# A change to a kernel

A Trainium2 kernel in Tile. Each change is traced through the code before it is run; then its result is given, and at the end why.

## The reference

~~~python
import jax, jax.numpy as jnp
from jax import lax
import numpy as np
D_MODEL = 1024
BATCH = 1
SEQ = 256
DEPTH = 1
DEC_BATCH = 1
DEC_SEQ = 1024
PAST_LEN = 128
N_GROUPS = 4
D_POOL = D_MODEL
D_CONV = D_MODEL
D_FNET = D_MODEL
G_POOL = D_POOL // N_GROUPS
G_FNET = D_FNET // N_GROUPS
POOL_WINDOWS = (2, 4, 8, 16)
CONV_WIDTH = 31
CONV_PAD = CONV_WIDTH // 2
D_FF = 4 * D_MODEL
D_PLE = 256
N_BRANCH = 3
D_IN = D_POOL + 2 * D_CONV + D_FNET + N_BRANCH * D_MODEL
SPLITS = (D_POOL, D_POOL + 2 * D_CONV, D_POOL + 2 * D_CONV + D_FNET)
EPS = 1e-6
kernel_name = "hybrid_pool_conv_fourier_encoder"
def rmsnorm(x, g):
    xf = x.astype(jnp.float32)
    y = xf * lax.rsqrt(jnp.mean(xf * xf, axis=-1, keepdims=True) + EPS)
    return (y * g.astype(jnp.float32)).astype(x.dtype)
def layernorm(x, g, b):
    xf = x.astype(jnp.float32)
    mu = jnp.mean(xf, axis=-1, keepdims=True)
    xc = xf - mu
    var = jnp.mean(xc * xc, axis=-1, keepdims=True)
    y = xc * lax.rsqrt(var + EPS) * g.astype(jnp.float32) + b.astype(jnp.float32)
    return y.astype(x.dtype)
def pool_mixer(u, w, scale):
    B, S, _ = u.shape
    uf = u.astype(jnp.float32).reshape(B, S, N_GROUPS, G_POOL)
    c = jnp.concatenate([jnp.zeros((B, 1, N_GROUPS, G_POOL), jnp.float32),
                         jnp.cumsum(uf, axis=1)], axis=1)
    t = np.arange(S)
    means = []
    for gi, win in enumerate(POOL_WINDOWS):
        lo = np.maximum(t - win // 2, 0)
        hi = np.minimum(t + win // 2 - 1, S - 1)
        cnt = (hi - lo + 1).astype(np.float32)
        cg = c[:, :, gi, :]
        means.append((cg[:, hi + 1] - cg[:, lo]) / jnp.asarray(cnt)[None, :, None])
    pooled = (jnp.stack(means, axis=2) - uf).astype(u.dtype)
    y = jnp.einsum('bsgc,gcd->bsgd', pooled, w).reshape(B, S, D_MODEL)
    return y * scale
def conv_mixer(u2, conv_w, conv_b, ln_g, ln_b, w_out):
    a, g = jnp.split(u2, 2, axis=-1)
    v = a * jax.nn.sigmoid(g)
    v = lax.conv_general_dilated(v, conv_w[:, None, :], window_strides=(1,),
                                 padding=[(CONV_PAD, CONV_PAD)],
                                 dimension_numbers=('NWC', 'WIO', 'NWC'),
                                 feature_group_count=D_CONV) + conv_b
    v = jax.nn.silu(layernorm(v, ln_g, ln_b))
    return v @ w_out
def fnet_mixer(u, w):
    B, S, _ = u.shape
    uf = u.astype(jnp.float32).reshape(B, S, N_GROUPS, G_FNET)
    f = jnp.fft.fft2(uf, axes=(1, 3), norm='ortho').real.astype(u.dtype)
    return jnp.einsum('bsgc,gcd->bsgd', f, w).reshape(B, S, D_MODEL)
def trunk(x, p, norm_mix_g, w_in, b_gate, pool_w, pool_scale, conv_w, conv_b,
          conv_ln_g, conv_ln_b, conv_out_w, fnet_w, w_o, norm_ff_g, w_ff1, w_ff2,
          norm_ple_g, w_ple_gate, w_ple_proj, final_norm_g):
    h = x
    B, S, _ = x.shape
    for i in range(DEPTH):
        xn = rmsnorm(h, norm_mix_g[i])
        z = xn @ w_in[i]
        u_pool, u_conv, u_fnet, gate_pre = jnp.split(z, SPLITS, axis=-1)
        gates = jax.nn.sigmoid(gate_pre + b_gate[i]).reshape(B, S, N_BRANCH, D_MODEL)
        y_a = pool_mixer(u_pool, pool_w[i], pool_scale[i])
        y_b = conv_mixer(u_conv, conv_w[i], conv_b[i], conv_ln_g[i], conv_ln_b[i], conv_out_w[i])
        y_c = fnet_mixer(u_fnet, fnet_w[i])
        merged = gates[:, :, 0] * y_a + gates[:, :, 1] * y_b + gates[:, :, 2] * y_c
        h = h + merged @ w_o[i]
        hf = rmsnorm(h, norm_ff_g[i]) @ w_ff1[i]
        h = h + jnp.square(jax.nn.relu(hf)) @ w_ff2[i]
        pg = jax.nn.sigmoid(rmsnorm(h, norm_ple_g[i]) @ w_ple_gate[i])
        h = h + (p[i] @ w_ple_proj[i]) * pg
    return rmsnorm(h, final_norm_g)
def setup_inputs(seed: int = 0) -> dict:
    key = jax.random.key(seed)
    ks = jax.random.split(key, 24)
    def nrm(k, shape, scale):
        return jax.random.normal(k, shape, jnp.float32) * scale
    def gain(k, shape):
        return 1.0 + 0.02 * jax.random.normal(k, shape, jnp.float32)
    L, D = DEPTH, D_MODEL
    return {
        "x_prompt": nrm(ks[0], (BATCH, SEQ, D), 1.0),
        "x_sample": nrm(ks[1], (DEC_BATCH, DEC_SEQ, D), 1.0),
        "p_prompt": nrm(ks[2], (DEPTH, BATCH, SEQ, D_PLE), 1.0),
        "p_sample": nrm(ks[3], (DEPTH, DEC_BATCH, DEC_SEQ, D_PLE), 1.0),
        "norm_mix_g": gain(ks[4], (L, D)),
        "w_in": nrm(ks[5], (L, D, D_IN), D ** -0.5),
        "b_gate": nrm(ks[6], (L, N_BRANCH * D), 0.02),
        "pool_w": nrm(ks[7], (L, N_GROUPS, G_POOL, G_POOL), G_POOL ** -0.5),
        "pool_scale": gain(ks[8], (L, D)),
        "conv_w": nrm(ks[9], (L, CONV_WIDTH, D_CONV), CONV_WIDTH ** -0.5),
        "conv_b": nrm(ks[10], (L, D_CONV), 0.02),
        "conv_ln_g": gain(ks[11], (L, D_CONV)),
        "conv_ln_b": nrm(ks[12], (L, D_CONV), 0.02),
        "conv_out_w": nrm(ks[13], (L, D_CONV, D), D_CONV ** -0.5),
        "fnet_w": nrm(ks[14], (L, N_GROUPS, G_FNET, G_FNET), G_FNET ** -0.5),
        "w_o": nrm(ks[15], (L, D, D), D ** -0.5),
        "norm_ff_g": gain(ks[16], (L, D)),
        "w_ff1": nrm(ks[17], (L, D, D_FF), D ** -0.5),
        "w_ff2": nrm(ks[18], (L, D_FF, D), D_FF ** -0.5),
        "norm_ple_g": gain(ks[19], (L, D)),
        "w_ple_gate": nrm(ks[20], (L, D, D), D ** -0.5),
        "w_ple_proj": nrm(ks[21], (L, D_PLE, D), D_PLE ** -0.5),
        "final_norm_g": gain(ks[22], (D,)),
    }
def reference(x_prompt, x_sample, p_prompt, p_sample, norm_mix_g, w_in, b_gate, pool_w,
              pool_scale, conv_w, conv_b, conv_ln_g, conv_ln_b, conv_out_w, fnet_w, w_o,
              norm_ff_g, w_ff1, w_ff2, norm_ple_g, w_ple_gate, w_ple_proj, final_norm_g):
    y_prompt = trunk(x_prompt, p_prompt, norm_mix_g, w_in, b_gate, pool_w, pool_scale, conv_w,
                     conv_b, conv_ln_g, conv_ln_b, conv_out_w, fnet_w, w_o, norm_ff_g, w_ff1,
                     w_ff2, norm_ple_g, w_ple_gate, w_ple_proj, final_norm_g)
    y_sample = trunk(x_sample, p_sample, norm_mix_g, w_in, b_gate, pool_w, pool_scale, conv_w,
                     conv_b, conv_ln_g, conv_ln_b, conv_out_w, fnet_w, w_o, norm_ff_g, w_ff1,
                     w_ff2, norm_ple_g, w_ple_gate, w_ple_proj, final_norm_g)
    return (y_prompt, y_sample)
_first_inputs = setup_inputs
def setup_inputs(seed=0):
    import zlib
    import numpy as np
    out = dict(_first_inputs(seed))
    spreads = {}
    factors = {'norm_mix_g': 4.44,
     'b_gate': 8.0,
     'pool_scale': 63.68,
     'conv_b': 39.118,
     'conv_ln_g': 200.0,
     'conv_ln_b': 200.0,
     'norm_ff_g': 13.89,
     'norm_ple_g': 200.0,
     'final_norm_g': 22.523,
     'w_ple_gate': 25.136,
     'p_prompt': 8.0,
     'p_sample': 8.0,
     'w_ple_proj': 8.0}
    for name, (base, spread) in spreads.items():
        noise = np.random.default_rng([zlib.crc32(name.encode()), seed]).standard_normal(out[name].shape)
        drawn = base * np.exp(spread * noise) if base else spread * noise
        out[name] = __import__('jax').numpy.asarray(drawn.astype(out[name].dtype))
    for name, factor in factors.items():
        out[name] = (out[name] * factor).astype(out[name].dtype)
    return out
_narrow_inputs = setup_inputs
def setup_inputs(seed=0):
    out = dict(_narrow_inputs(seed))
    wider = {'conv_ln_g': 4.23,
     'conv_ln_b': 4.32,
     'fnet_w': 3.9,
     'norm_ple_g': 4.55,
     'final_norm_g': 3.19}
    for name, times in wider.items():
        mean = out[name].mean()
        out[name] = (mean + times * (out[name] - mean)).astype(out[name].dtype)
    return out
_drawn_inputs = setup_inputs
def setup_inputs(seed=0):
    import zlib
    import numpy as np
    out = dict(_drawn_inputs(seed))
    spreads = {}
    factors = {}
    for name, (base, spread) in spreads.items():
        noise = np.random.default_rng([zlib.crc32(name.encode()), seed]).standard_normal(out[name].shape)
        drawn = base * np.exp(spread * noise) if base else spread * noise
        out[name] = __import__('jax').numpy.asarray(drawn.astype(out[name].dtype))
    for name, factor in factors.items():
        out[name] = (out[name] * factor).astype(out[name].dtype)
    return out
~~~

## The kernel

This version passes the check below. Parts that the changes do not touch are left out, as marked.

~~~python
from collections import deque
import numpy as np
import concourse.bass as bass
import concourse.tile as tile
from concourse import mybir
F32 = mybir.dt.float32
F32R = mybir.dt.float32r
AF = mybir.ActivationFunctionType
ALU = mybir.AluOpType
P = 128
KT = 8
S = 1024
R = 256
T = S + R
SLOT = 1288
WIDE = 1328
GAP = 15
TAPS = 31
CW = S + GAP + R
NB = ((0, 512), (512, 512), (1024, 256))
EW, OW = 642, 638
EPS = 1e-6
V_GMIX, V_GFF, V_GPLE, V_GFIN, V_BG, V_PS, V_CB, V_LG, V_LB, V_CWT = 0, 8, 16, 24, 32, 56, 64, 72, 80, 88
NV = V_CWT + KT * TAPS
NEDGE = 4 * 40
NCONST = NV + P + 10 + 1 + NEDGE
class Weights:
    def __init__(self, nc, pool, units):
        self.nc, self.pool, self.units = nc, pool, units
        self.raw, self.split = {}, {}
        self.loaded = self.prepared = self.at = 0
    def load(self, upto):
        while self.loaded < min(upto, len(self.units)):
            i = self.loaded
            self.raw[i] = self.pool.tile([P, 1024], F32, tag="wr", bufs=2, name=f"wr{i}")
            self.nc.sync.dma_start(out=self.raw[i], in_=self.units[i][1])
            self.loaded += 1
    def load_into(self, tiles):
        for t in tiles:
            self.nc.sync.dma_start(out=t[:, :1024], in_=self.units[self.loaded][1])
            self.raw[self.loaded] = t[:, :1024]
            self.loaded += 1
    def prepare(self, upto):
        nc = self.nc
        while self.prepared < min(upto, len(self.units)):
            i = self.prepared
            self.load(i + 1)
            raw = self.raw.pop(i)
            eng = self.units[i][0]
            hi = self.pool.tile([P, 1024], F32R, tag="wh", bufs=3, name=f"wh{i}")
            lo = self.pool.tile([P, 1024], F32R, tag="wl", bufs=3, name=f"wl{i}")
            if eng in "dq":
                nc.vector.tensor_copy(out=hi, in_=raw)
            else:
                nc.scalar.activation(out=hi, in_=raw, func=AF.Copy)
            (nc.gpsimd if eng in "pq" else nc.vector).tensor_tensor(
                out=lo, in0=raw, in1=hi[:, :].bitcast(F32), op=ALU.subtract)
            self.split[i] = (hi, lo)
            self.prepared += 1
    def next(self, ahead=2, loads=3):
        i = self.at
        self.at += 1
        self.prepare(i + 1 + ahead)
        self.load(i + loads + ahead)
        return self.split.pop(i)
def trunk_tile(tc, nc, a):
    from contextlib import ExitStack
    with ExitStack() as ctx:
        _trunk(ctx, tc, nc, a)
def _trunk(ctx, tc, nc, a):
    cp = ctx.enter_context(tc.tile_pool(name="const", bufs=1))
    wp = ctx.enter_context(tc.tile_pool(name="wts", bufs=2))
    bp = ctx.enter_context(tc.tile_pool(name="big", bufs=1))
    dp = ctx.enter_context(tc.tile_pool(name="spill", bufs=1, space=bass.MemoryType.DRAM))
    pm = ctx.enter_context(tc.tile_pool(name="pm", bufs=2, space=bass.MemoryType.PSUM))
    pq = ctx.enter_context(tc.tile_pool(name="pq", bufs=2, space=bass.MemoryType.PSUM))
    ctx.enter_context(tc.manual_schedule(engines={mybir.EngineType.SP}))
    dve, act, pe, pool, sp = nc.vector, nc.scalar, nc.tensor, nc.gpsimd, nc.sync
    BUFS = dict(R=16, F=8, v=2, c=2, q=2, s=3)
    count = [0]
    def slot(tag, dt=F32, name="x"):
        count[0] += 1
        cols = WIDE if tag in "vc" else SLOT
        return bp.tile([P, cols], dt, tag=tag, bufs=BUFS[tag], name=f"{name}{count[0]}")
    def spill(cols, name):
        count[0] += 1
        return dp.tile([P, cols], F32, tag=f"{name}{count[0]}", name=f"d_{name}{count[0]}")
    def mm_psum():
        count[0] += 1
        return pm.tile([P, 1536], F32, tag="mm", name=f"mm{count[0]}")
    def sm_psum():
        count[0] += 1
        return pq.tile([P, 512], F32, tag="sm", name=f"sm{count[0]}")
    def f32(ap):
        return ap.bitcast(F32)
    cst = cp.tile([P, NCONST], F32, name="cst")
# ... lines 97 to 104 left out
    mean_col = cp.tile([P, 1], F32, name="mean_col")
    dve.memset(mean_col, 1.0 / 1024.0)
    def vec(base, i):
        return cst[:, base + i:base + i + 1]
    bg = deque()
    def pump(budget):
        while bg and budget > 0:
            try:
                budget -= next(bg[0])
            except StopIteration:
                bg.popleft()
    def drain():
        pump(1e9)
    def passes(ps, w, x, wc, xo, blocks, first, last):
        (wh, wl), (xh, xl) = w, x
        for n, (ww, xx) in enumerate(((wh, xh), (wh, xl), (wl, xh))):
            for po, xb, size in blocks:
                ins = pe.matmul(ps[:, po:po + size], ww[:, wc:wc + P], xx[:, xo + xb:xo + xb + size],
                                start=first and n == 0, stop=last and n == 2)
        return ins
    TB = tuple((b, b, n) for b, n in NB)
    def mtile(ps, w, xs, wcs, blocks=TB, xo=0, first=True, last=True):
        for j, (x, wc) in enumerate(zip(xs, wcs)):
            passes(ps, w, x, wc, xo, blocks, first and j == 0, last and j == len(xs) - 1)
    def split(src, tag, name, cols=T, lo_tag=None, eng=dve):
        hi = slot(tag, dt=F32R, name=name + "h")
        lo = slot(lo_tag or tag, dt=F32R, name=name + "l")
        act.activation(out=hi[:, :cols], in_=src[:, :cols], func=AF.Copy)
        eng.tensor_tensor(out=lo[:, :cols], in0=src[:, :cols], in1=f32(hi[:, :cols]), op=ALU.subtract)
        return hi, lo
    def token_rsqrt(ss, lo=0, hi=T):
        n = (hi - lo) // P
        pc = sm_psum()
        for j in range(n):
            pe.matmul(pc[:, j:j + 1], ss[:, lo + j * P:lo + (j + 1) * P], ones_col, start=True, stop=True)
        count[0] += 1
        c = cp.tile([P, 10], F32, tag="cmp", bufs=2, name=f"cmp{count[0]}")
        r = cp.tile([P, 10], F32, tag="cmr", bufs=2, name=f"cmr{count[0]}")
        dve.tensor_scalar(out=c[:, :n], in0=pc[:, :n], scalar1=1.0 / 1024.0, scalar2=EPS,
                          op0=ALU.mult, op1=ALU.add)
        pool.tensor_tensor(out=r[:, :n], in0=c[:, :n], in1=mhalf[:, :n], op=ALU.pow)
        return r
    def token_rows(r, dst, lo=0, hi=T, by_dma=True):
        n = (hi - lo) // P
        if by_dma:
            ps = sm_psum()
            pe.matmul(ps[:n, :P], r[:, :n], ident, start=True, stop=True)
            count[0] += 1
            rt = cp.tile([10, P], F32, tag="cmt", bufs=1, name=f"cmt{count[0]}")
            act.activation(out=rt[:n, :], in_=ps[:n, :P], func=AF.Copy)
            d = dp.tile([1, T], F32, tag=f"rt{count[0]}", name=f"d_rt{count[0]}")
            sp.dma_start(out=d[:, lo:hi].rearrange("o (j p) -> (o j) p", p=P), in_=rt[:n, :])
            sp.dma_start(out=dst[:, lo:hi], in_=d[:, lo:hi].to_broadcast([P, hi - lo]))
            return
        for j0 in range(0, n, 4):
            ps = sm_psum()
            m = min(4, n - j0)
            for j in range(m):
                pe.matmul(ps[:, j * P:(j + 1) * P], r[:, j0 + j:j0 + j + 1].to_broadcast([P, P]), ident,
                          start=True, stop=True)
            act.activation(out=dst[:, lo + j0 * P:lo + (j0 + m) * P], in_=ps[:, :m * P], func=AF.Copy)
    def token_stat(ss, dst, by_dma=True):
        token_rows(token_rsqrt(ss), dst, by_dma=by_dma)
    def stat_steps(ss, dst, k0, k1):
        r = []
        return {k0: lambda: r.append(token_rsqrt(ss)), k1: lambda: token_rows(r[0], dst)}
    w_in = a["w_in"]
    folded = [spill(1024, "wf") for _ in range(8)]
    pool_in = [spill(2048, "wp") for _ in range(4)]
    w_fold = a["w_fold"]
    units = [("d", a["w_proj"][0]), ("d", a["w_proj"][1]), ("d", a["w_fnet"][0]), ("d", w_fold[6]), ("p", w_fold[7])]
    units += [("d", a["w_fnet"][1])] + [("p", w_fold[i]) for i in (4, 5, 2, 3, 0, 1)]
    units += [("p", pool_in[g][:, n * 1024:(n + 1) * 1024]) for g in (3, 2, 1, 0) for n in (1, 0)]
    units += [("a", w_in[24]), ("a", w_in[25])]
    units += [("a", folded[g]) for g in range(4)]
    units += [("a", a["w_sp"])]
    units += [("a", folded[4 + g]) for g in range(4)]
    for i in range(8):
        units += [("p", w_in[8 + i]), ("p", w_in[i])]
        if i < 7:
            units += [("p", w_in[26 + 2 * i]), ("p", w_in[27 + 2 * i])]
    units += [("p", w_in[40 + i]) for i in range(8)]
    units += [("d", a["w_conv"][i]) for i in range(8)]
    units += [("d", a["w_o"][i]) for i in range(8)]
    for j in range(8):
        units += [("d", a["w_ff1"][4 * j + i]) for i in range(4)]
        units += [("d", a["w_ff2"][4 * j + i]) for i in range(4)]
    units += [("q", a["w_gate"][i]) for i in range(8)] + [("p", a["w_gate"][i]) for i in range(5)]
    def row_tile(name):
        count[0] += 1
        return cp.tile([P, T], F32, tag="rb", bufs=1, name=f"{name}_{count[0]}")
    W = Weights(nc, wp, units)
    K8 = [k * P for k in range(KT)]
    pt = []
    for k in range(2):
        t = slot("q", name="pT")
        sp.dma_start(out=t[:, :T], in_=a["pT"][k])
        pt.append(t)
        W.load(k + 1)
    F = []
    for k in range(KT):
        t = slot("F", name="xT")
        sp.dma_start(out=t[:, :T], in_=a["xT"][k])
        F.append(t)
    sp.dma_start(out=cst, in_=a["cst"])
    W.load(3)
    rb = row_tile("rb")
    proj_d = spill(8 * T, "proj")
    ph, mw_d, X = [], [], []
    ss = slot("c", name="ss")
    def square(k):
        if k == 0:
            act.activation(out=ss[:, :T], in_=F[k][:, :T], func=AF.Square)
        else:
            sq = slot("v", name="sq")
            act.activation(out=sq[:, :T], in_=F[k][:, :T], func=AF.Square)
            dve.tensor_tensor(out=ss[:, :T], in0=ss[:, :T], in1=sq[:, :T], op=ALU.add)
    def proj(ps, w, i, k):
        passes(ps, w, ph[k], k * 512 + (i % 4) * P, 0, TB, k == 0, k == 1)
    def proj_out(i, ps):
        st = slot("R" if i < 5 else "s", name="prj")
        act.activation(out=st[:, :T], in_=ps[:, :T], func=AF.Copy)
        pool.dma_start(out=proj_d[:, i * T:(i + 1) * T], in_=st[:, :T])
    def channel_map(g, w, pm_, ps_):
        b = (g % 2) * 512
        for h in range(2):
            for k in range(2):
                co = h * 256 + k * P
                for n, (cw, ww) in enumerate(((co, w[0]), (co, w[1]), (co + 512, w[0]))):
                    pe.matmul(pm_[:, h * 256:(h + 1) * 256], ct[:, cw:cw + P], ww[:, b + k * 256:b + (k + 1) * 256],
                              start=k == 0 and n == 0, stop=k == 1 and n == 2)
        for k in range(2):
            for n in range(2):
                pe.matmul(ps_, ct[:, 1027 - g:1027 - g + P], w[n][:, b + k * 256:b + (k + 1) * 256],
                          start=k == 0 and n == 0, stop=k == 1 and n == 1)
        return pm_, ps_
    def channel_map_out(g, pm_, ps_):
        t = slot("cv"[g % 2], dt=F32R, name="mw")
        for src, h, l, n in ((pm_[:, :512], t[:, :512], t[:, 512:1024], 512),
                             (ps_[:4], mid[0][:4, g * 256:(g + 1) * 256], mid[1][:4, g * 256:(g + 1) * 256], 256)):
            act.activation(out=h, in_=src, func=AF.Copy)
            dve.tensor_tensor(out=l, in0=src, in1=f32(h), op=ALU.subtract)
        md = spill(1024, "mw")
        act.dma_start(out=md, in_=f32(t[:, :1024]))
        mw_d.append(md)
    def xn_scale(k):
        dve.scalar_tensor_tensor(out=F[k][:, :T], in0=F[k][:, :T], scalar=vec(V_GMIX, k), in1=rb,
                                 op0=ALU.mult, op1=ALU.mult)
    def pool_raw(b):
        t = slot("s", name="wpr")
        sp.dma_start(out=t[:, :1024], in_=a["w_pool"][b])
        return t
    def pool_split(raw, eng):
        hi, lo = slot("R", dt=F32R, name="wph"), slot("R", dt=F32R, name="wpl")
        if eng is dve:
            dve.tensor_copy(out=hi[:, :1024], in_=raw[:, :1024])
        else:
            act.activation(out=hi[:, :1024], in_=raw[:, :1024], func=AF.Copy)
        eng.tensor_tensor(out=lo[:, :1024], in0=raw[:, :1024], in1=f32(hi[:, :1024]), op=ALU.subtract)
        return hi, lo
    def fold_step(g, h, eng):
        w, m = W.next(0, 3), wp[g // 2]
        ps = mm_psum()
        b = (g % 2) * 512
        for k in range(4):
            for c in range(2):
                for n, (x, y) in enumerate(((0, 0), (0, 1), (1, 0))):
                    pe.matmul(ps[:, k * 256:(k + 1) * 256], w[x][:, c * 512 + k * P:c * 512 + (k + 1) * P],
                              m[y][:, b + c * 256:b + (c + 1) * 256], start=c == 0 and n == 0, stop=c == 1 and n == 2)
        st = slot("s", name="wf")
        out = st[:, :1024].rearrange("p (n k j) -> p k n j", n=2, k=4)
        src = ps[:, :1024].rearrange("p (k n j) -> p k n j", n=2, k=4)
        if eng is dve:
            dve.tensor_copy(out=out, in_=src)
        else:
            act.activation(out=out, in_=src, func=AF.Copy)
        pool.dma_start(out=pool_in[g].rearrange("p (n x) -> p n x", n=2)[:, :, h * 512:(h + 1) * 512],
                       in_=st[:, :1024].rearrange("p (n x) -> p n x", n=2))
    def map_step(g, w):
        channel_map_out(g, *channel_map(g, w, sm_psum(), sm_psum()[:, :256]))
    xnh = []
    def xn_hi(k):
        hi = slot("R", dt=F32R, name="xnh")
        xnh.append(hi)
        return act.activation(out=hi[:, :T], in_=F[k][:, :T], func=AF.Copy)
    def xn_lo(k, eng=dve):
        lo = slot("R", dt=F32R, name="xnl")
        ins = eng.tensor_tensor(out=lo[:, :T], in0=F[k][:, :T], in1=f32(xnh[k][:, :T]), op=ALU.subtract)
        X.append((xnh[k], lo))
        return ins
    E = mybir.EngineType
    with tc.manual_schedule(engines={E.PE, E.DVE, E.Activation}):
        for k in range(2):
            hi, lo = slot("R", dt=F32R, name="ph"), slot("R", dt=F32R, name="pl")
            act.activation(out=hi[:, :T], in_=pt[k][:, :T], func=AF.Copy)
            if k == 0:
                W.prepare(1)
            dve.tensor_tensor(out=lo[:, :T], in0=pt[k][:, :T], in1=f32(hi[:, :T]), op=ALU.subtract)
            ph.append((hi, lo))
        W.prepare(2)
        w = W.next(0, 1)
        pss = [mm_psum(), mm_psum()]
        for k in range(2):
            (wh, wl), (xh, xl) = w, ph[k]
            three = (wh, xh), (wl, xh), (wh, xl)
            for j, n in ((j, n) for j in range(3) for n in range(2)) if k == 0 else (
                    (j, n) for n in range(2) for j in range(3)):
                    ww, xx = three[j]
                    wc = k * 512 + n * P
                    for po, xb, size in TB:
                        pe.matmul(pss[n][:, po:po + size], ww[:, wc:wc + P], xx[:, xb:xb + size],
                                  start=k == 0 and j == 0, stop=k == 1 and j == 2)
        square(0)
        square(1)
        proj_out(0, pss[0])
        square(2)
        proj_out(1, pss[1])
        square(3)
        ct = slot("R", dt=F32R, name="ct")
        pool.dma_start(out=ct[:, :1156], in_=a["dft"][5][:, :1156])
        def proj_tile(i):
            ps = mm_psum()
            proj(ps, w, i, 0)
            proj(ps, w, i, 1)
            return ps
        proj_out(2, proj_tile(2))
        square(4)
        square(5)
        proj_out(3, proj_tile(3))
        wpr = pool_raw(1)
        w = W.next(0, 2)
        ps = proj_tile(4)
        square(6)
        square(7)
        proj_out(4, ps)
        W.prepare(3)
        W.load(4)
        ps = proj_tile(5)
        r = token_rsqrt(ss)
        proj_out(5, ps)
        wp = {1: pool_split(wpr, dve)}
        W.prepare(4)
        W.load(5)
        ps = proj_tile(6)
        token_rows(r, rb)
        proj_out(6, ps)
        ps = proj_tile(7)
        proj_out(7, ps)
        W.prepare(5)
        mid = [slot("q", dt=F32R, name="mid") for _ in range(2)]
        wf = W.next(0, 3)
        map_step(0, wf)
        fold_step(3, 0, act)
        map_step(1, wf)
        W.prepare(6)
        wpr = pool_raw(0)
        xn_scale(0)
        xn_hi(0)
        xn_scale(1)
        fold_step(3, 1, dve)
        xn_lo(0)
        wf = W.next(0, 3)
        W.prepare(7)
        map_step(2, wf)
        xn_hi(1)
        fold_step(2, 0, act)
        W.prepare(8)
        wp[0] = pool_split(wpr, pool)
        xn_scale(2)
        map_step(3, wf)
        xn_hi(2)
        xn_lo(1)
        fold_step(2, 1, dve)
        W.prepare(9)
        xn_scale(3)
        xn_hi(3)
        xn_lo(2)
        fold_step(1, 0, act)
        W.prepare(10)
        xn_scale(4)
        xn_lo(3, pool)
        xn_hi(4)
        fold_step(1, 1, dve)
        W.prepare(11)
        xn_lo(4)
        xn_scale(5)
        xn_hi(5)
        fold_step(0, 0, act)
        W.prepare(12)
        xn_lo(5)
        xn_scale(6)
        xn_hi(6)
        fold_step(0, 1, act)
        W.prepare(13)
        xn_lo(6)
        xn_scale(7)
        last = xn_hi(7), xn_lo(7)
        wu = [W.next(0, 2), W.next(0, 3)]
        pss_u = [mm_psum(), mm_psum()]
        for k in range(10):
            for n in range(2):
                j = k - 2 * n
                if 0 <= j < KT:
                    passes(pss_u[n], wu[n], X[j], K8[j], 0, TB, j == 0, j == KT - 1)
    msp_d = dp.tile([12, 1024], F32, tag="msp", name="d_msp")
    for n, t in enumerate((mid[0], mid[1], mid[0])):
        act.dma_start(out=msp_d[4 * n:4 * n + 4, :], in_=f32(t[:4, :1024]))
    def fold(k):
        x = F[k]
        t = slot("s", name="fold")
        act.activation(out=t[:, 0:513:512], in_=x[:, 0:513:512], func=AF.Copy)
        dve.tensor_tensor(out=t[:, 1:512], in0=x[:, 1:512], in1=x[:, 1023:512:-1], op=ALU.add)
        yield .62
        dve.tensor_tensor(out=t[:, 513:1024], in0=x[:, 1:512], in1=x[:, 1023:512:-1], op=ALU.subtract)
        yield .62
        dve.tensor_tensor(out=x[:, 513:640], in0=x[:, 1025:1152], in1=x[:, 1279:1152:-1], op=ALU.add)
        dve.tensor_tensor(out=x[:, 642:769], in0=x[:, 1025:1152], in1=x[:, 1279:1152:-1], op=ALU.subtract)
        act.activation(out=x[:, 512:642:129], in_=x[:, 1024:1153:128], func=AF.Copy)
        act.activation(out=x[:, 640:641], in_=t[:, 256:257], func=AF.Copy)
        yield .4
        dve.tensor_tensor(out=x[:, 0:256], in0=t[:, 0:256], in1=t[:, 512:256:-1], op=ALU.add)
        dve.tensor_tensor(out=x[:, 256:512], in0=t[:, 0:256], in1=t[:, 512:256:-1], op=ALU.subtract)
        yield .67
        dve.tensor_tensor(out=x[:, 769:1024], in0=t[:, 513:768], in1=t[:, 1023:768:-1], op=ALU.subtract)
        dve.tensor_tensor(out=x[:, 1024:1280], in0=t[:, 513:769], in1=t[:, 1023:767:-1], op=ALU.add)
        yield .67
    pooled_d = [None] * 8
    def pooled(i, u):
        win = 1 + i // 2
        e = edge[:, (win - 1) * 40:win * 40]
        s, lo, hi = u, 0, 1304
        bufs = [slot("c", name="w1"), slot("c", name="w2")]
        for n in range(win):
            h = (0, 1, 2, 4)[n]
            d = bufs[n % 2]
            if n == 0:
                lo += 1
# ... lines 442 to 447 left out
        for c0, c1, e0 in ((8, 16, 0), (1024, 1048, 8), (1288, 1296, 32)):
            dve.tensor_tensor(out=s[:, c0:c1], in0=s[:, c0:c1], in1=e[:, e0:e0 + c1 - c0], op=ALU.mult)
        r = bufs[win % 2]
        for c0, n, o0 in ((8, S, 0), (1040, R, S)):
            dve.scalar_tensor_tensor(out=r[:, o0:o0 + n], in0=s[:, c0:c0 + n], scalar=1.0 / (1 << win),
                                     in1=u[:, c0:c0 + n], op0=ALU.mult, op1=ALU.subtract)
        pooled_d[i] = spill(T, "pl")
        act.dma_start(out=pooled_d[i], in_=r[:, :T])
        yield 1.8
    def pair(xs, blocks=TB, between=()):
        between = dict(between)
        ws = [W.next(), W.next(1)]
        pss = [mm_psum(), mm_psum()]
        for k in range(len(xs) + 2):
# ... lines 462 to 470 left out
    def single():
        w = W.next()
        ps = mm_psum()
        for j in range(KT):
            ins = passes(ps, w, X[j], K8[j], 0, TB, j == 0, j == KT - 1)
            if j in inside:
                with tc.issue_after(ins.ins):
                    inside.pop(j)()
        return ps
    def up_evac(i, ps):
        u = slot("v", name="up")
        for c0, c1 in ((0, 8), (1032, 1040), (1296, 1304)):
            pool.memset(u[:, c0:c1], 0.0)
        act.activation(out=u[:, 8:1032], in_=ps[:, :S], func=AF.Copy)
        act.activation(out=u[:, 1040:1296], in_=ps[:, S:T], func=AF.Copy)
        return u
    gate_d = []
    def gate(i):
        ps = single()
        st = slot("s", name="gt")
        act.activation(out=st[:, :T], in_=ps[:, :T], func=AF.Sigmoid, bias=vec(V_BG, i))
        d = spill(T, "gate")
        act.dma_start(out=d, in_=st[:, :T])
        gate_d.append(d)
    Z = []
    def zsplit(k):
        Z.append(split(F[k], "svcqFFFF"[k], "z", lo_tag="svcqFFFs"[k]))
        yield 1.4
    def fold_weights(g):
        p, m = slot("s", name="wf"), slot("s", name="wf")
        act.dma_start(out=p[:, :1024], in_=w_in[16 + 2 * g])
        act.dma_start(out=m[:, :1024], in_=w_in[17 + 2 * g])
        t = row_tile("wf")
        dve.tensor_tensor(out=t[:, :1024], in0=p[:, :1024], in1=m[:, :1024], op=ALU.add)
        yield 1.14
        dve.tensor_tensor(out=m[:, :1024], in0=p[:, :1024], in1=m[:, :1024], op=ALU.subtract)
        act.dma_start(out=folded[g], in_=t[:, :1024])
        act.dma_start(out=folded[4 + g], in_=m[:, :1024])
        yield 1.14
    fold_q = [fold(k) for k in range(KT)]
    for i, ps in enumerate(pss_u):
        bg.append(pooled(7 - i, up_evac(i, ps)))
        bg.append(fold_q.pop(0))
    with tc.issue_after(last[0].ins), tc.issue_after(last[1].ins):
        pump(12)
    for i in range(2, 8):
        ps = single()
        u = up_evac(i, ps)
        bg.append(pooled(7 - i, u))
        bg.append(fold_q.pop(0))
        if i < 6:
            bg.append(fold_weights(i - 2))
        with tc.issue_after(last[0].ins), tc.issue_after(last[1].ins):
            pump(13)
    bg.extend(zsplit(k) for k in range(KT - 1))
    for i in range(2):
        gate(i)
        pump(13)
    bg.append(zsplit(KT - 1))
    drain()
    EB = ((0, 0, 322), (512, 322, 320))
    OB = ((0, 0, 320), (512, 320, 318))
    u_d = {}
    def u_evac(key, ps, blocks, cols):
        st = slot("F", dt=F32R, name="u")
        for po, xo, n in blocks:
            act.activation(out=st[:, xo:xo + n], in_=ps[:, po:po + n], func=AF.Copy)
            dve.tensor_tensor(out=st[:, cols + xo:cols + xo + n], in0=ps[:, po:po + n],
                              in1=f32(st[:, xo:xo + n]), op=ALU.subtract)
        if key == ("e", "sp"):
            d = dp.tile([12, EW], F32, tag="usp", name="d_usp")
            for r, c0 in enumerate((0, 0, cols)):
                act.dma_start(out=d[4 * r:4 * r + 4, :], in_=f32(st[:4, c0:c0 + cols]))
        else:
            d = spill(2 * cols, "u")
            act.dma_start(out=d, in_=f32(st[:, :2 * cols]))
        u_d[key] = d
    for g in (0, 1, 2, 3, "sp"):
        w = W.next()
        ps = mm_psum()
        mtile(ps, w, Z, K8, EB)
        u_evac(("e", g), ps, EB, EW)
    for g in range(4):
        w = W.next()
        ps = mm_psum()
        mtile(ps, w, Z, K8, OB, xo=EW)
        u_evac(("o", g), ps, OB, OW)
    C = [None] * 8
    lsum = []
    def conv(i, v):
# ... lines 561 to 564 left out
        yield .9
        dve.tensor_scalar(out=acc[1][:, :CW], in0=v[:, 1:1 + CW], scalar1=wt(1), scalar2=None, op0=ALU.mult)
        yield .9
        for tap in range(2, TAPS):
# ... lines 569 to 577 left out
        if i == 0:
            t = slot("q", name="lsum")
            lsum.append(t)
            act.activation(out=t[:, :T], in_=c[:, :T], func=AF.Copy)
        else:
            t = lsum[0]
# ... lines 584 to 586 left out
    def swish_splits():
        while free and waiting:
            SW.append(split(C[waiting.popleft()], "R", "sw"))
            yield 1.4
    def layernorm():
        t = lsum[0]
        mu = slot("v", name="mu")
        def mean():
            for b, n in NB:
                ps = sm_psum()
                pe.matmul(ps[:, :n], mean_col.to_broadcast([P, P]), t[:, b:b + n], start=True, stop=True)
                act.activation(out=mu[:, b:b + n], in_=ps[:, :n], func=AF.Copy)
        inside[6] = mean
        yield 1e9
        ss = slot("v", name="lss")
        for i in range(8):
            c = C[i]
            dve.tensor_tensor(out=c[:, :T], in0=c[:, :T], in1=mu[:, :T], op=ALU.subtract)
            yield 1.4
            if i == 0:
# ... lines 607 to 616 left out
        for i in range(8):
# ... lines 618 to 624 left out
            yield 1.4
            waiting.append(i)
            yield from swish_splits()
    for i in range(8):
# ... lines 629 to 634 left out
        for c0 in (0, GAP + S, GAP + S + GAP + R):
            pool.memset(v[:, c0:c0 + GAP], 0.0)
        dve.tensor_tensor(out=v[:, GAP:GAP + S], in0=pa[:, :S], in1=sg[:, :S], op=ALU.mult)
        dve.tensor_tensor(out=v[:, 2 * GAP + S:2 * GAP + T], in0=pa[:, S:T], in1=sg[:, S:T], op=ALU.mult)
        bg.append(conv(i, v))
        pump(12)
        for n in range(2 if i < 7 else 0):
            gate(2 + 2 * i + n)
            pump(13.5)
    bg.append(layernorm())
    for i in range(16, 24):
        gate(i)
        if i == 23:
            free.append(True)
            bg.appendleft(swish_splits())
        pump(13.5)
    drain()
    def reload(d, tag="s", name="rl", cols=T, dt=F32):
        t = slot(tag, dt=dt, name=name)
        (pool if dt == F32R else sp).dma_start(out=t[:, :cols], in_=d)
        return t
    X = SW
    M = [None] * 8
    D = [None] * 6
    def dft_load(i, tag):
        D[i] = slot(tag, dt=F32R, name="dft")
        pool.dma_start(out=D[i], in_=a["dft"][i])
    def contribute(m, gt, product):
        if M[m] is None:
            M[m] = slot("F", name="m")
            product(M[m])
        else:
            product(gt)
            dve.tensor_tensor(out=M[m][:, :T], in0=M[m][:, :T], in1=gt[:, :T], op=ALU.add)
    def conv_out(m, ps, gt):
        contribute(m, gt, lambda d: dve.tensor_tensor(
            out=d[:, :T], in0=ps[:, :T], in1=gt[:, :T], op=ALU.mult))
    def pool_out(m, r, gt):
        contribute(m, gt, lambda d: dve.scalar_tensor_tensor(
            out=d[:, :T], in0=r[:, :T], scalar=vec(V_PS, m), in1=gt[:, :T], op0=ALU.mult, op1=ALU.mult))
    MW, UP = {}, {}
    def m_load(g):
        t = MW[g] = slot("v", dt=F32R, name="mw")
        pool.dma_start(out=t[:, :1024], in_=mw_d[g])
        pool.dma_start(out=t[:12, 1024:1280], in_=msp_d[:, g * 256:(g + 1) * 256])
    def u_load(g):
        UP[g] = (reload(u_d[("e", g)], "c", "ue", 2 * EW, F32R), reload(u_d[("o", g)], "c", "uo", 2 * OW, F32R))
    def usp_load():
        nonlocal usp
        usp = slot("R", dt=F32R, name="usp")
        pool.dma_start(out=usp[:12, :EW], in_=u_d[("e", "sp")])
    usp = None
    PAIRS = ((("e", 0), ("e", 128)), (("e", 256), ("e", 384)), (("e", 512), ("e", 514)),
             (("o", 127), ("o", 254)), (("o", 382), ("o", 510)), (("o", 0),))
    evac = []
    def channel_dft(g, loc):
# ... lines 691 to 693 left out
        for j, pair in enumerate(PAIRS):
            ps = sm_psum()
            if j < 5:
                pt_.append(slot("R", dt=F32R, name="pp"))
            for q, (par, c0) in enumerate(pair):
                out = ps[:, q * 256:(q + 1) * 256]
# ... lines 700 to 716 left out
    def gate_add(keep=0):
        while len(gated) > keep:
            m, y, gt = gated.pop(0)
            if m > 4:
                dve.tensor_tensor(out=y[:, :T], in0=y[:, :T], in1=gt[:, :T], op=ALU.mult)
            dve.tensor_tensor(out=M[m][:, :T], in0=M[m][:, :T], in1=y[:, :T], op=ALU.add)
# ... lines 723 to 727 left out
            def tab(i, o0, n):
                return D[i][:, o0:o0 + n], D[i + 1][:, o0:o0 + n]
            def terms(out, *ts):
                for j, (key, (hi, lo)) in enumerate(ts):
                    (th, oh), (tl, ol) = loc[key]
                    seq = [(th, oh, hi), (tl, ol, hi)]
                    if lo is not None:
                        seq.append((th, oh, lo))
                    for n, (t, off, c) in enumerate(seq):
                        pe.matmul(out, t[:, off + ct * P:off + (ct + 1) * P], c,
                                  start=j == 0 and n == 0, stop=j == len(ts) - 1 and n == len(seq) - 1)
# ... lines 739 to 766 left out
    def step_load(kind, m):
        if kind == "conv":
            return reload(gate_d[8 + m], "s", "gt")
        return reload(pooled_d[m], "vc"[m % 2], "pl"), reload(gate_d[m], "q", "gt")
# ... lines 771 to 792 left out
    X = []
    with tc.manual_schedule(engines={mybir.EngineType.PE}):
        next(first)
        for _ in first:
# ... lines 797 to 819 left out
    H = [None] * 8
    ss = None
    def square_sum(i, ss, h, lo=0, hi=T, tag="v", sq_tag="q"):
        if ss is None:
            ss = slot(tag, name="hss")
            act.activation(out=ss[:, lo:hi], in_=h[:, lo:hi], func=AF.Square)
        else:
            sq = slot(sq_tag, name="hsq")
            act.activation(out=sq[:, lo:hi], in_=h[:, lo:hi], func=AF.Square)
            dve.tensor_tensor(out=ss[:, lo:hi], in0=ss[:, lo:hi], in1=sq[:, lo:hi], op=ALU.add)
        return ss
    def scaled_split(h, g, name):
        hi = slot("R", dt=F32R, name=name + "h")
        lo = slot("R", dt=F32R, name=name + "l")
        act.activation(out=hi[:, :T], in_=h[:, :T], func=AF.Copy, scale=g)
        dve.scalar_tensor_tensor(out=lo[:, :T], in0=h[:, :T], scalar=g, in1=f32(hi[:, :T]),
                                 op0=ALU.mult, op1=ALU.subtract)
        return hi, lo
    def h_evac(i, ps):
        nonlocal ss
        x = reload(a["xT"][i])
        H[i] = slot("F", name="h")
        dve.tensor_tensor(out=H[i][:, :T], in0=ps[:, :T], in1=x[:, :T], op=ALU.add)
        ss = square_sum(i, ss, H[i])
    for i, ps in enumerate(pair(X)):
# ... lines 845 to 847 left out
    X = [scaled_split(H[k], vec(V_GFF, k), "hn") for k in range(KT)]
# ... lines 849 to 851 left out
    XP = []
# ... lines 853 to 923 left out
    with tc.manual_schedule(engines={E.PE, E.DVE, E.Activation, E.Pool}):
# ... lines 925 to 930 left out
        def quarter(t, n):
            return t[:, (n % 4) * R:(n % 4 + 1) * R]
        def gate_a(n):
            t = quarter(tk, n)
            dve.tensor_tensor(out=t, in0=pss[n][:, :R], in1=rb2[:, S:T], op=ALU.mult)
            act.activation(out=t, in_=t, func=AF.Sigmoid)
        def gate_b(n):
            i = order[n]
            t = quarter(tk, n)
            h = H[i][:, S:T]
            dve.tensor_tensor(out=t, in0=t, in1=quarter(pj2[i // 4], i), op=ALU.mult)
            dve.tensor_tensor(out=h, in0=h, in1=t, op=ALU.add)
        def gate_c(n, eng):
            i = order[n]
            h = H[i][:, S:T]
            sq = wk[:, (1 + n % 4) * R:(2 + n % 4) * R] if n else fs2
            act.activation(out=sq, in_=h, func=AF.Square)
            if n:
                eng.tensor_tensor(out=fs2, in0=fs2, in1=sq, op=ALU.add)
            act.activation(out=quarter(hy[i // 4], i), in_=h, func=AF.Copy, scale=vec(V_GFIN, i))
        def out_first(i, eng):
            y = H[i][:, :S]
            if eng is dve:
                dve.scalar_tensor_tensor(out=y, in0=y, scalar=vec(V_GFIN, i), in1=rb[:, :S],
                                         op0=ALU.mult, op1=ALU.mult)
            else:
                eng.tensor_tensor(out=y, in0=y, in1=rb[:, :S], op=ALU.mult)
            sp.dma_start(out=a["yT"][i][:, :S], in_=y)
# ... lines 959 to 1008 left out
def _round12(x):
    m, e = np.frexp(x.astype(np.float32).astype(np.float64))
    return np.ldexp(np.round(m * 4096.0) / 4096.0, e).astype(np.float32)
def _dft_tables():
    t = np.zeros((6, P, SLOT), np.float64)
    lo = np.zeros((6, P, SLOT), bool)
    s = np.arange(P)[:, None].astype(np.float64)
    pi = np.pi
    def put(i, o, v):
        t[i, :, o:o + v.shape[1]] = v
# ... lines 1019 to 1048 left out
    hi = _round12(t)
# ... lines 1050 to 1061 left out
        def factor(size, t):
            cnt = min(t + h - 1, size - 1) - max(t - h, 0) + 1
            return win / cnt
# ... lines 1065 to 1072 left out
    def unit(w, m):
        return w.reshape(KT, P, m, P).transpose(2, 1, 0, 3).reshape(m, P, KT * P)
# ... lines 1075 to 1078 left out
    wf = w[:, 3 * 1024:4 * 1024]
    cols = []
# ... lines 1081 to 1096 left out
    for name, src in (("w_pool", i["pool_w"][0]), ("w_fnet", i["fnet_w"][0])):
        out[name] = src.reshape(2, 2, 2, P, 256).transpose(0, 3, 1, 2, 4).reshape(2, P, 1024)
    def cols_of(v, n):
        return v.reshape(n, P).T
# ... lines 1101 to 1109 left out
def kernel(**inputs):
    import concourse.bacc as bacc
    from concourse.bass_utils import run_bass_kernel_spmd
    arrays = _layout({k: np.asarray(v) for k, v in inputs.items()})
    nc = bacc.Bacc("TRN2", target_bir_lowering=False, num_devices=1)
    aps = {k: nc.dram_tensor(f"in_{k}", v.shape, F32, kind="ExternalInput").ap() for k, v in arrays.items()}
    aps["yT"] = nc.dram_tensor("out_yT", (KT, P, T), F32, kind="ExternalOutput").ap()
    with tile.TileContext(nc) as tc:
        trunk_tile(tc, nc, aps)
    res = run_bass_kernel_spmd(nc, [{f"in_{k}": v for k, v in arrays.items()}], core_ids=[0])
    y = res.results[0]["out_yT"].reshape(1024, T)
    return (np.ascontiguousarray(y[:, S:].T).reshape(1, R, 1024), np.ascontiguousarray(y[:, :S].T).reshape(1, S, 1024))
~~~

## The check

Each version is built for the chip and then run in the instruction-level simulator with its race detector on. The run must end, and the outputs must be finite and agree with the reference within bounds. A version can fail by a data race, a semaphore race, a deadlock, NaN or inf, wrong values, a read of memory that it has not written, or a refusal by the build. The simulator fills memory that was never written with NaN and refuses most reads of bytes that still belong to an earlier tile. Tile gives a tile its slot at its first write; tiles of one tag take their slots in the order in which the code first writes them, while other ready work may be reordered; a deadlock over slots is found when the kernel is built.

## Change 1, to the kernel above

~~~diff
--- before.py
+++ after.py
@@ -32,14 +32,20 @@
     def load(self, upto):
         while self.loaded < min(upto, len(self.units)):
             i = self.loaded
-            self.raw[i] = self.pool.tile([P, 1024], F32, tag="wr", bufs=2, name=f"wr{i}")
-            self.nc.sync.dma_start(out=self.raw[i], in_=self.units[i][1])
+            if self.units[i][1] is not None:
+                self.raw[i] = self.pool.tile([P, 1024], F32, tag="wr", bufs=2, name=f"wr{i}")
+                self.nc.sync.dma_start(out=self.raw[i], in_=self.units[i][1])
             self.loaded += 1
     def load_into(self, tiles):
         for t in tiles:
             self.nc.sync.dma_start(out=t[:, :1024], in_=self.units[self.loaded][1])
             self.raw[self.loaded] = t[:, :1024]
             self.loaded += 1
+    def operands(self):
+        i = self.prepared
+        self.prepared += 1
+        self.split[i] = tuple(self.pool.tile([P, 1024], F32R, tag=t, bufs=3, name=f"{t}{i}") for t in ("wh", "wl"))
+        return self.split[i]
     def prepare(self, upto):
         nc = self.nc
         while self.prepared < min(upto, len(self.units)):
@@ -47,16 +53,13 @@
             self.load(i + 1)
             raw = self.raw.pop(i)
             eng = self.units[i][0]
-            hi = self.pool.tile([P, 1024], F32R, tag="wh", bufs=3, name=f"wh{i}")
-            lo = self.pool.tile([P, 1024], F32R, tag="wl", bufs=3, name=f"wl{i}")
+            hi, lo = self.operands()
             if eng in "dq":
                 nc.vector.tensor_copy(out=hi, in_=raw)
             else:
                 nc.scalar.activation(out=hi, in_=raw, func=AF.Copy)
             (nc.gpsimd if eng in "pq" else nc.vector).tensor_tensor(
                 out=lo, in0=raw, in1=hi[:, :].bitcast(F32), op=ALU.subtract)
-            self.split[i] = (hi, lo)
-            self.prepared += 1
     def next(self, ahead=2, loads=3):
         i = self.at
         self.at += 1
@@ -170,11 +173,11 @@
         return {k0: lambda: r.append(token_rsqrt(ss)), k1: lambda: token_rows(r[0], dst)}
     w_in = a["w_in"]
     folded = [spill(1024, "wf") for _ in range(8)]
-    pool_in = [spill(2048, "wp") for _ in range(4)]
+    pool_in = [spill(2048, "wp") for _ in range(3)]
     w_fold = a["w_fold"]
-    units = [("d", a["w_proj"][0]), ("d", a["w_proj"][1]), ("d", a["w_fnet"][0]), ("d", w_fold[6]), ("p", w_fold[7])]
-    units += [("d", a["w_fnet"][1])] + [("p", w_fold[i]) for i in (4, 5, 2, 3, 0, 1)]
-    units += [("p", pool_in[g][:, n * 1024:(n + 1) * 1024]) for g in (3, 2, 1, 0) for n in (1, 0)]
+    units = [("d", a["w_proj"][0]), ("d", a["w_proj"][1]), ("d", a["w_fnet"][0]), ("d", w_fold[0]), ("d", w_fold[1])]
+    units += [("d", a["w_fnet"][1])] + [("p", w_fold[i]) for i in range(2, 8)] + [(None, None)] * 2
+    units += [("p", pool_in[g][:, n * 1024:(n + 1) * 1024]) for g in (2, 1, 0) for n in (1, 0)]
     units += [("a", w_in[24]), ("a", w_in[25])]
     units += [("a", folded[g]) for g in range(4)]
     units += [("a", a["w_sp"])]
@@ -195,6 +198,10 @@
         return cp.tile([P, T], F32, tag="rb", bufs=1, name=f"{name}_{count[0]}")
     W = Weights(nc, wp, units)
     K8 = [k * P for k in range(KT)]
+    def pool_raw(b, tag):
+        t = slot(tag, name="wpr")
+        sp.dma_start(out=t[:, :1024], in_=a["w_pool"][b])
+        return t
     pt = []
     for k in range(2):
         t = slot("q", name="pT")
@@ -207,7 +214,8 @@
         sp.dma_start(out=t[:, :T], in_=a["xT"][k])
         F.append(t)
     sp.dma_start(out=cst, in_=a["cst"])
-    W.load(3)
+    wpr = pool_raw(0, "s")
+    W.load(4)
     rb = row_tile("rb")
     proj_d = spill(8 * T, "proj")
     ph, mw_d, X = [], [], []
@@ -245,15 +253,11 @@
             act.activation(out=h, in_=src, func=AF.Copy)
             dve.tensor_tensor(out=l, in0=src, in1=f32(h), op=ALU.subtract)
         md = spill(1024, "mw")
-        act.dma_start(out=md, in_=f32(t[:, :1024]))
+        sp.dma_start(out=md, in_=f32(t[:, :1024]))
         mw_d.append(md)
     def xn_scale(k):
         dve.scalar_tensor_tensor(out=F[k][:, :T], in0=F[k][:, :T], scalar=vec(V_GMIX, k), in1=rb,
                                  op0=ALU.mult, op1=ALU.mult)
-    def pool_raw(b):
-        t = slot("s", name="wpr")
-        sp.dma_start(out=t[:, :1024], in_=a["w_pool"][b])
-        return t
     def pool_split(raw, eng):
         hi, lo = slot("R", dt=F32R, name="wph"), slot("R", dt=F32R, name="wpl")
         if eng is dve:
@@ -262,8 +266,9 @@
             act.activation(out=hi[:, :1024], in_=raw[:, :1024], func=AF.Copy)
         eng.tensor_tensor(out=lo[:, :1024], in0=raw[:, :1024], in1=f32(hi[:, :1024]), op=ALU.subtract)
         return hi, lo
-    def fold_step(g, h, eng):
-        w, m = W.next(0, 3), wp[g // 2]
+    first_u = []
+    def fold_step(g, h, eng=act):
+        w, m = W.next(0, 1), wp[g // 2]
         ps = mm_psum()
         b = (g % 2) * 512
         for k in range(4):
@@ -271,15 +276,24 @@
                 for n, (x, y) in enumerate(((0, 0), (0, 1), (1, 0))):
                     pe.matmul(ps[:, k * 256:(k + 1) * 256], w[x][:, c * 512 + k * P:c * 512 + (k + 1) * P],
                               m[y][:, b + c * 256:b + (c + 1) * 256], start=c == 0 and n == 0, stop=c == 1 and n == 2)
+        src = ps[:, :1024].rearrange("p (k n j) -> p n k j", n=2, k=4)
+        cols = slice(h * 512, (h + 1) * 512)
+        if g == 3:
+            if h == 0:
+                first_u.extend((W.operands(), W.operands()))
+            for n in range(2):
+                hi, lo = (t[:, cols].rearrange("p (k j) -> p k j", k=4) for t in first_u[1 - n])
+                act.activation(out=hi, in_=src[:, n], func=AF.Copy)
+                dve.tensor_tensor(out=lo, in0=src[:, n], in1=f32(hi), op=ALU.subtract)
+            return
         st = slot("s", name="wf")
-        out = st[:, :1024].rearrange("p (n k j) -> p k n j", n=2, k=4)
-        src = ps[:, :1024].rearrange("p (k n j) -> p k n j", n=2, k=4)
+        out = st[:, :1024].rearrange("p (n k j) -> p n k j", n=2, k=4)
         if eng is dve:
             dve.tensor_copy(out=out, in_=src)
         else:
             act.activation(out=out, in_=src, func=AF.Copy)
-        pool.dma_start(out=pool_in[g].rearrange("p (n x) -> p n x", n=2)[:, :, h * 512:(h + 1) * 512],
-                       in_=st[:, :1024].rearrange("p (n x) -> p n x", n=2))
+        sp.dma_start(out=pool_in[g].rearrange("p (n x) -> p n x", n=2)[:, :, cols],
+                     in_=st[:, :1024].rearrange("p (n x) -> p n x", n=2))
     def map_step(g, w):
         channel_map_out(g, *channel_map(g, w, sm_psum(), sm_psum()[:, :256]))
     xnh = []
@@ -322,6 +336,7 @@
         square(3)
         ct = slot("R", dt=F32R, name="ct")
         pool.dma_start(out=ct[:, :1156], in_=a["dft"][5][:, :1156])
+        W.load_into([slot("R", name="wr") for _ in range(2)])
         def proj_tile(i):
             ps = mm_psum()
             proj(ps, w, i, 0)
@@ -331,20 +346,20 @@
         square(4)
         square(5)
         proj_out(3, proj_tile(3))
-        wpr = pool_raw(1)
-        w = W.next(0, 2)
+        w = W.next(0, 0)
         ps = proj_tile(4)
         square(6)
         square(7)
         proj_out(4, ps)
         W.prepare(3)
-        W.load(4)
+        W.load(7)
+        wp = [pool_split(wpr, dve)]
+        wpr = pool_raw(1, "v")
+        W.prepare(4)
+        W.load(8)
         ps = proj_tile(5)
         r = token_rsqrt(ss)
         proj_out(5, ps)
-        wp = {1: pool_split(wpr, dve)}
-        W.prepare(4)
-        W.load(5)
         ps = proj_tile(6)
         token_rows(r, rb)
         proj_out(6, ps)
@@ -352,54 +367,58 @@
         proj_out(7, ps)
         W.prepare(5)
         mid = [slot("q", dt=F32R, name="mid") for _ in range(2)]
-        wf = W.next(0, 3)
+        wf = W.next(0, 1)
         map_step(0, wf)
-        fold_step(3, 0, act)
+        fold_step(0, 0)
         map_step(1, wf)
-        W.prepare(6)
-        wpr = pool_raw(0)
+        W.prepare(7)
+        W.load(9)
+        fold_step(0, 1)
         xn_scale(0)
         xn_hi(0)
+        W.prepare(8)
+        W.load(10)
+        wp.append(pool_split(wpr, pool))
+        wf = W.next(0, 1)
+        map_step(2, wf)
+        xn_lo(0)
+        fold_step(1, 0)
         xn_scale(1)
-        fold_step(3, 1, dve)
-        xn_lo(0)
-        wf = W.next(0, 3)
-        W.prepare(7)
-        map_step(2, wf)
+        map_step(3, wf)
         xn_hi(1)
-        fold_step(2, 0, act)
-        W.prepare(8)
-        wp[0] = pool_split(wpr, pool)
+        W.prepare(9)
+        W.load(11)
+        xn_lo(1)
         xn_scale(2)
-        map_step(3, wf)
+        fold_step(1, 1, dve)
+        W.prepare(10)
+        W.load(12)
         xn_hi(2)
-        xn_lo(1)
+        xn_lo(2)
+        xn_scale(3)
+        fold_step(2, 0)
+        W.prepare(11)
+        W.load(15)
+        xn_hi(3)
+        xn_lo(3)
         fold_step(2, 1, dve)
-        W.prepare(9)
-        xn_scale(3)
-        xn_hi(3)
-        xn_lo(2)
-        fold_step(1, 0, act)
-        W.prepare(10)
+        W.prepare(12)
+        W.load(16)
         xn_scale(4)
-        xn_lo(3, pool)
         xn_hi(4)
-        fold_step(1, 1, dve)
-        W.prepare(11)
-        xn_lo(4)
+        fold_step(3, 0)
+        xn_lo(4, pool)
         xn_scale(5)
+        fold_step(3, 1)
         xn_hi(5)
-        fold_step(0, 0, act)
-        W.prepare(12)
+        W.prepare(15)
         xn_lo(5)
         xn_scale(6)
         xn_hi(6)
-        fold_step(0, 1, act)
-        W.prepare(13)
-        xn_lo(6)
+        xn_lo(6, pool)
         xn_scale(7)
         last = xn_hi(7), xn_lo(7)
-        wu = [W.next(0, 2), W.next(0, 3)]
+        wu = [W.next(0, 3), W.next(0, 3)]
         pss_u = [mm_psum(), mm_psum()]
         for k in range(10):
             for n in range(2):
~~~

### Trace

1. Hunks in order.
- `load` skips a unit whose source is `None`; the new `operands` hands out one `wh`/`wl` pair (3 slots each) and advances `prepared`; `prepare` uses it.
- `pool_in` shrinks to 3 DRAM tiles of 2048 columns; `units` is reordered with two `(None, None)` entries.
- `pool_raw` moves up and takes a tag; `wpr` for block 0 goes to tag `s`; `W.load(4)` replaces `W.load(3)`.
- The `mw` spill and the `pool_in` store move to the SP queue.
- `fold_step` for `g == 3` writes straight into `first_u` operands; the other groups store to `pool_in[g]`.
- `W.load_into` puts two raws into tag `R`.
- The schedule is rewritten: folds run 0, 1, 2, 3 with explicit `W.load` calls; `wu` uses `W.next(0, 3)` twice.

2. Unit numbering. 0 and 1 are `w_proj`, 2 is `w_fnet[0]`, 3 and 4 are `w_fold[0]` and `[1]`, 5 is `w_fnet[1]`, 6 to 11 are `w_fold[2..7]`, 12 and 13 are `None`. From `for g in (2, 1, 0) for n in (1, 0)`: 14 is `pool_in[2][:, 1024:2048]`, 15 is `pool_in[2][:, 0:1024]`, then 16 to 19.
The `next` calls take 0, 1, 2 (`wf`), 3 for fold(0,0), 4 for fold(0,1), 5 (`wf`), 6 and 7 for fold(1,·), 8 and 9 for fold(2,·), 10 and 11 for fold(3,·), 12 and 13 for `wu`. Fold (g,h) gets `w_fold[2g+h]`, the mapping of the old order. `wp[g // 2]` is block 0 then block 1. The pairing holds.

3. Do the `wh`/`wl` slots suffice? Going through in code order: `prepare(4)` fills unit 3 after unit 0's last use in `proj_tile(3)`; `prepare(5)` fills 4 with 2 and 3 live; `prepare(7)` fills 5 and 6 with only 4 live; `prepare(8)` leaves 5, 6, 7. At fold(3,0), unit 10's matmuls precede the evacuation, so 11, 12, 13 are live, exactly three. `prepare(15)` fills 14 after fold(3,1) has released 11. No cycle here.

4. Do `first_u` halves match units 12 and 13? Before, 12 was `n = 1` and 13 was `n = 0`. `first_u[1 - n]` gives 12 to `n = 1`. `src[:, n]` is [128, 4, 128] and `t[:, cols]` with `k=4` is [128, 4, 128]; both values of h cover columns 0:512 and 512:1024. `hi` is written by ScalarE from PSUM; `lo` is a VectorE op with one PSUM input and one SBUF input, within the limit of one PSUM input that the Trainium skill (PSUM page) states. The new operands are legal.

5. The `wr` slots and the SP order. Raw 2 waits for the prepare of unit 0, raw 3 for unit 1; 4 and 5 live in `R`. Raw 6 needs unit 2 prepared, which `W.prepare(3)` does before `W.load(7)`; raw 7 follows `W.prepare(4)`; raw 8 follows `W.prepare(7)`; raws 9, 10, 11 follow `prepare(8)`, `(9)`, `(10)`. Raw 14 needs raw 10's slot, freed by `W.prepare(11)`. Each release stands earlier in the code than the load that wants it, so SP does not lock up behind a load.

6. Tags `R`, `v`, `s`. The `R` tiles live when `xn_hi(5)` is written are ten `xn` tiles, two for `wp[1]` at most, and the new one: under 16. At the end the sixteen `X` tiles fill the tag, after `ct`, the raws, `prj` and `wp` have been released. `wpr` in `v` is read by `pool_split(wpr, pool)` before `map_step(3)` needs its `v` slot. `s` holds `wpr`, `prj` and `wf` tiles, each drained by an earlier DMA. Closed.

7. Who writes the bytes of unit 14 before they are read? The load counter: `W.load(12)` leaves `loaded` at 12. The later code is
`fold_step(2, 0)`, `W.prepare(11)`, `W.load(15)`, `xn_hi(3)`, `xn_lo(3)`, `fold_step(2, 1, dve)`.
In `W.load(15)`, i = 12 and i = 13 have no source, so only the counter moves. i = 14 issues `self.nc.sync.dma_start(out=self.raw[14], in_=pool_in[2][:, 1024:2048])` there.

8. The writes to `pool_in[2]`: `sp.dma_start(out=pool_in[g].rearrange("p (n x) -> p n x", n=2)[:, :, cols], ...)` with `cols = slice(h * 512, (h + 1) * 512)`. Fold (2,0) has h = 0 and fills columns 0:512 and 1024:1536. Fold (2,1) has h = 1 and fills 512:1024 and 1536:2048. The read in step 7 covers 1024:2048, so columns 1536:2048 come from fold (2,1), which the code reaches only after the load.

9. Could another line order that store ahead of the read? Tile tracks dependencies in the order of the code, so the read depends on fold (2,0)'s store only, and the later store gets a write-after-read dependence. SP is in the outer `manual_schedule`, so its DMAs stay in code order and the load is issued first. The tile has a tag of its own and no other writer. Had the load stood after fold (2,1), as `W.load(16)` does for unit 15, the bytes would be there. Unit 15 reads columns 0:1024, complete by then.

10. What follows: half of raw 14 is never-written DRAM on every schedule. `W.prepare(15)` would split it into the weights of the third up-projection tile, so even an unchecked copy would carry NaN into `single()` and then the outputs. The later pairs, `pool_in[1]` and `pool_in[0]`, are loaded by the calls for `wu` and after, long after their stores.

11. Weighing. Numbering, slots, the SP order and the direct `first_u` path close. One fault stands and is certain: `W.load(15)` counts past the two `None` units and fetches half of `pool_in[2]` before `fold_step(2, 1, dve)` has stored its columns. The read of unwritten memory is met at that DMA, before any NaN reaches an output. The forecast is a failure by a read of memory that was never written; NaN on the way is the nearest alternative name for the same fault.

Verdict before the run: it reads memory that it has not written, or goes out of bounds (chance of passing: 4 in 100).

### Result

The version produced NaN or inf.

~~~text
NonfiniteError: d_wp11_87 has 65536 nan elements, 50%
~~~

## Trying a fix

Steps 7 and 8 found this. `d_wp11_87` matches `pool_in[2]`, the eleventh counted tile; 65536 of the 131072 elements fetched for unit 14 are columns 1536:2048, which `fold_step(2, 1, dve)` stores after `W.load(15)`. Unit 14 has to be fetched after that store.

~~~diff
--- before.py
+++ after.py
@@ -399,5 +399,4 @@
         fold_step(2, 0)
         W.prepare(11)
-        W.load(15)
         xn_hi(3)
         xn_lo(3)
~~~

`loaded` stays at 12 until `W.load(16)`, which skips 12 and 13 and fetches 14 and 15 after both stores of `pool_in[2]`. `W.prepare(12)` stands earlier and frees the `wr` slots of raws 10 and 11, so two slots suffice and SP does not block. `W.prepare(15)` still finds raw 14. No call in between asks for a unit above 11. What remains is a fault that the early stop hid in the rewritten schedule. Chance of passing: 89 in 100.

The patched version passed the check.

The run confirms that the deletion closes the fault in the simulator; the patched version was not run on a chip. It cures the fault and keeps the change, giving up only the fetch of unit 14 ahead of `fold_step(2, 1, dve)`. Moving `W.load(15)` below that line would serve too. "frees the `wr` slots of raws 10 and 11" is false for raw 10: `W.prepare(11)` freed it.

## Why change 1 failed

In straight code without a manual dependency, as here, Tile makes a read of a DRAM spill wait only for stores to it written earlier in the code. In the kernel before the change, the first load to reach `pool_in` was `load(13)`, called by `W.next(0, 3)` in `fold_step(0, 0, act)`, and `pool_in[2]` was first fetched by the second `W.next` of `wu`, after every fold. A chip (not run) would be harmed too: half of that weight tile would be whatever DRAM held before.

The trace in hindsight. Steps 7 to 9 decided it, and they hold. The check reported NaN, the name that step 11 puts second to a read of unwritten memory.

Step 10 is false where it says the later pairs are "loaded by the calls for `wu` and after". Those two calls run `load(15)` and `load(16)` with `loaded` already 16 and fetch nothing; the first `single()`, entry 14, fetches entry 16 in `prepare(17)` and entries 17 and 18 in `load(19)`.

Step 5 is false where it says that each release stands earlier in the code than the load that wants it: `W.load(4)` issues the loads of raws 2 and 3 before `W.prepare(1)` and `W.prepare(2)` are written. This does no harm, because those two calls need nothing that SP issues later. Step 6 is false where it has every `s` tile drained by a DMA: the `wpr` tile is read by `pool_split`.

The patched version bears out, in the simulator, the conclusions of steps 3, 5 and 6 that the slots and the SP order do not lock up. No second fault showed.

To carry over. When a prefetch list, its counter or the calls that load from it change, placeholder entries included, list which real entries each load call now reaches, and check that every column it reads from a spill is stored by a line earlier in the code, both halves of a two-step store included.
